# A change to a kernel

A Trainium2 kernel in raw Bass. Each change is traced through the code before it is run; then its result is given, and at the end why.

## The inputs

From the reference program:

~~~python
D_MODEL = 1024
BATCH = 1
SEQ = 512
DEPTH = 2
RET_WIDTH = D_MODEL // 2
RET_HEAD_DIM = 64
RET_HEADS = RET_WIDTH // RET_HEAD_DIM
DIFF_WIDTH = D_MODEL - RET_WIDTH
DIFF_HEAD_DIM = 64
DIFF_V_DIM = 2 * DIFF_HEAD_DIM
DIFF_HEADS = DIFF_WIDTH // DIFF_V_DIM
MIX_WIDTH = RET_WIDTH + DIFF_WIDTH
D_IN_PROJ = 4 * RET_WIDTH + 3 * DIFF_WIDTH
D_FF = -(-8 * D_MODEL // (3 * 256)) * 256
CHUNK = 128
Q_BLOCK = 128
EPS = 1e-6
CTX_LEN = 256
GRID_W = 64
N_MIXERS = 3
HEAD_DIM = 64
N_HEADS = D_MODEL // HEAD_DIM
N_KV_HEADS = max(1, N_HEADS // 4)
NA_WIN_H = 8
NA_WIN_W = 16
NA_QCOLS = 16
NA_KCOLS = NA_QCOLS + NA_WIN_W
SWA_RADIUS = 128
ROPE_THETA = 10000.0
D_FF_2 = ((8 * D_MODEL // 3 + 127) // 128) * 128
CONV_W = 3
RMS_EPS = 1e-6
NEG_INF = -1e30
N_LAYERS_NA = (DEPTH + N_MIXERS - 1) // N_MIXERS
N_LAYERS_SWA = (DEPTH + N_MIXERS - 2) // N_MIXERS
N_LAYERS_GA = (DEPTH + N_MIXERS - 3) // N_MIXERS
_drawn_inputs = setup_inputs
def setup_inputs(seed=0):
    out = dict(first_inputs(seed))
    for name, value in second_inputs(seed + 1).items():
        if name != "x":
            out[name + "_2"] = value
    return out
def setup_inputs(seed=0):
    import zlib
    import numpy as np
    out = dict(_drawn_inputs(seed))
    spreads = {}
    factors = {'ret_norm_g': 4.442,
     'dq_norm_g': 4.166,
     'dk_norm_g': 4.032,
     'lambda_q1': 2.861,
     'diff_norm_g': 3.921,
     'ffn_norm_g': 2.939,
     'ctx_2': 3.268,
     'b_mod_2': 3.475,
     'g_attn_2': 8.0,
     'g_ffn_2': 8.0,
     'na_g_q_2': 8.0,
     'na_g_k_2': 8.0,
     'na_rpb_2': 8.0,
     'swa_g_q_2': 8.0,
     'swa_g_k_2': 21.518,
     'swa_sink_2': 8.0,
     'ffn_conv_b_2': 8.0}
    for name, (base, spread) in spreads.items():
        noise = np.random.default_rng([zlib.crc32(name.encode()), seed]).standard_normal(out[name].shape)
        drawn = base * np.exp(spread * noise) if base else spread * noise
        out[name] = jnp.asarray(drawn.astype(out[name].dtype))
    for name, factor in factors.items():
        out[name] = (out[name] * factor).astype(out[name].dtype)
    return out
~~~

## The kernel

This version passes the check below. Parts that the changes do not touch are left out, as marked.

~~~python
from contextlib import ExitStack
import concourse.bass as bass
from concourse import mybir
import numpy as np
P = 128
D = 1024
KT = D // P
S = 512
C = 256
T2 = S + C
DEPTH = 2
HD = 64
D_FF = 2816
FT = D_FF // P
FH = FT // 2
# ... lines 16 to 42 left out
IDENT, ROT, PACK, SPREAD64, PACKX = 0, 1, 2, 3, 5
MOD_UNITS = 2 * DEPTH * 48
# ... lines 45 to 61 left out
def chunks(T):
    if T == S:
        return [(g, r, g * P + HD * r, S * (g // 2) + P * (g % 2) + HD * r) for r in range(2) for g in (0, 2, 1, 3)]
    return [(g, r, at_, at_) for r in range(4) for g in (0, 2, 1, 3) if g < 2 or r < 2
            for at_ in [2 * P * g + HD * r if g < 2 else S + P * (g - 2) + HD * r]]
def schedule():
# ... lines 68 to 80 left out
    def proj(weight, first, units, T, tile0, func="copy"):
# ... lines 82 to 90 left out
    def hidden(kind, weight, first, T, layer, half):
# ... lines 92 to 94 left out
    for l in range(DEPTH):
# ... lines 96 to 103 left out
        for half in range(2):
            hidden("glu", "w_gu", 44 * l + 22 * half, S, l, half)
            resid("w_down", 16 * l + 8 * half, S, None, FH)
# ... lines 107 to 114 left out
    for half in range(2):
        hidden("conv", "w_up2", 22 * half, T2, 0, half)
        resid("w_down2", 8 * half, T2, (0, 5), FH)
# ... lines 118 to 126 left out
    for half in range(2):
        hidden("conv", "w_up2", 44 + 22 * half, S, 1, half)
        resid("w_down2", 16 + 8 * half, S, (1, 5), FH)
    add("end")
    for ph, after in zip(phases, phases[1:]):
        after["fresh"] = ph if "weight" in after and ph["kind"] in POOL_TILES else None
        ph["norm_T"] = after["T"] if after["kind"] in ("late", "norm") else None
    return phases
def ahead(phases):
    out, moved = [], None
    for n, ph in enumerate(phases):
        if "weight" in ph:
            out.append(dict(ph, pairs=(1, ph["units"] // 2)) if ph is moved else ph)
            moved = None
        else:
            if moved is None and ph["kind"] != "end":
# ... lines 143 to 146 left out
def segments(T, at=S):
    segs = [(0, 0, S, 0)]
    if T == T2:
        segs.append((S, at, C, 1))
    return segs
# ... lines 152 to 159 stand in the diff
def build(nc, d, out):
    phases = schedule()
    total_units = phases[-1]["unit0"]
    rope_hn0 = next(p["hn0"] for p in phases if p.get("weight") == "swa_qkv")
    def roped(ph):
        return ph["kind"] == "normed" and ph["weight"] == "swa_qkv" and ph["T"] == S
    with ExitStack() as stack:
        def sem(name):
            return stack.enter_context(nc.semaphore(name))
        top = [nc.sbuf_base]
        names = [0]
        def at(offset, shape, dt=F32, name="t"):
            names[0] += 1
            return nc.alloc_sbuf_tensor_at(f"{name}{names[0]}", shape, dt, offset=offset)
        def nbytes(shape):
            n = 4
            for s in shape[1:]:
                n *= s
            return (n + LINE - 1) // LINE * LINE
        def sb(name, shape, dt=F32):
            t = at(top[0], shape, dt, name)
            top[0] += nbytes(shape)
            return t
        class Area:
            def __init__(self, offset, size):
                self.offset, self.end = offset, offset + size
            def __call__(self, name, shape, dt=F32):
                t = at(self.offset, shape, dt, name)
                self.offset += nbytes(shape)
# ... lines 189 to 193 left out
        wide_size = nbytes([P, 24, T2])
# ... lines 195 to 200 left out
        w_raw = [sb(f"w_raw{i}", [P, UNIT]) for i in range(2)]
        w_hi = [sb(f"w_hi{i}", [P, UNIT], F32R) for i in range(2)]
        w_lo = [sb(f"w_lo{i}", [P, UNIT], F32R) for i in range(2)]
        small = sb("small", [P, NSMALL])
# ... lines 205 to 210 stand in the diff
        zero1 = sb("zero1", [P, 1])
        eps1 = sb("eps1", [P, 1])
        lgam = sb("lgam", [P, DEPTH * 16 + 2])
        lam = sb("lam", [P, 16])
# ... lines 215 to 225 left out
        temp_size = 4 * nbytes([P, 4 + ACTW])
# ... lines 227 to 230 left out
        proj1 = at(wide_at, [P, 28, S], F32, "proj1")
        wide = Area(wide_at, wide_size)
        a_hi = wide("a_hi", [P, FH, ACTW], F32R)
        a_lo = wide("a_lo", [P, FH, ACTW], F32R)
        conv_z = wide("conv_z", [P, ACTW])
        wide = Area(wide_at, wide_size)
        b_hi = wide("b_hi", [P, FH, S], F32R)
        b_lo = wide("b_lo", [P, FH, S], F32R)
        wide = Area(wide_at, wide_size)
        n_xn = [wide(f"n_xn{i}", [P, T2]) for i in range(4)]
        lam_vec = wide("lam_vec", [P, DEPTH * 4, HD])
        lam_prod = wide("lam_prod", [P, HD])
        spare = at(wide_at + 2 * nbytes([P, FH, S]), [P, 6, S], F32R, "spare")
        wide = Area(wide_at + nbytes([P, 28, S]), wide_size - nbytes([P, 28, S]))
# ... lines 245 to 247 left out
        temp = Area(temp_at, temp_size)
        u_pad = [temp(f"u_pad{i}", [P, 4 + ACTW]) for i in range(2)]
        conv_y = [temp(f"conv_y{i}", [P, ACTW]) for i in range(2)]
        temp = Area(temp_at, temp_size)
# ... lines 252 to 257 stand in the diff
        hn_hi, hn_lo = temp("hn_hi", [P, 4 * P], F32R), temp("hn_lo", [P, 4 * P], F32R)
        temp = Area(temp_at, temp_size)
        r_dpos, r_dneg, d_dist = temp("r_dpos", [P, STRIP]), temp("r_dneg", [P, STRIP]), temp("d_dist", [P, STRIP])
        r_mid = temp("r_mid", [P, 2, P])
        x_rs = [temp("x_rs0", [P, P]), at(h_at + h_size // 2 - nbytes([P, P]), [P, P], name="x_rs1")]
        temp = Area(temp_at, temp_size)
        glu_g = temp("glu_g", [P, S])
        glu_a = temp("glu_a", [P, S])
        area = Area(h_at, h_size // 2 - nbytes([P, P]))
# ... lines 267 to 269 left out
        d_bias = [at(wide_at + nbytes([P, 28, S]) + nbytes([P, D]), [P, STRIP], name="d_bias0"),
# ... lines 271 to 276 left out
        tile_size, early_size = nbytes([P, T2]), EARLY * nbytes([P, T2])
# ... lines 278 to 281 left out
        n_vs = [at(mask0_at, [P, 9, P], name="n_vs0"), area("n_vs1", [P, 9, P])]
        n_bias = at(temp_at, [P, 2, 3, S], name="n_bias")
        early_size = (EARLY - 1) * tile_size + nbytes([P, S])
# ... lines 285 to 287 left out
        wide = Area(wide_at + nbytes([P, 12, T2]), wide_size - nbytes([P, 12, T2]))
# ... lines 289 to 293 left out
        ps = stack.enter_context(nc.psum_tensor("ps", [P, 8 * 512], F32))
        acc = [ps[:, 1024 * i:1024 * i + 1024] for i in range(2)]
        sums = [ps[:, 2048 + 1024 * i:3072 + 1024 * i] for i in range(2)]
# ... lines 297 to 302 left out
        def spread_out(T):
            if T == S:
                return sums[0].rearrange("p (a n) -> p a n", a=2)[:, :, 0:2 * P]
            return sums[0][:, 0:T].rearrange("p (a n) -> p a n", a=2)
        def h_tile(part, kind, k):
            h = (h_hi, h_lo)[part]
# ... lines 309 to 312 left out
            return spare[:, 3 * part + k - 4, :]
        def like(ap, kind, k):
            return ap.rearrange("p (a n) -> p a n", a=2) if kind == "glu" and k < 4 else ap
        n_packed = bank(7, HD)
# ... lines 317 to 327 left out
        n_sq_ready, n_sum, n_std = sem("n_sq_ready"), sem("n_sum"), sem("n_std")
        n_recip, n_cast, n_xn_ready, n_scaled, n_added = sem("n_recip"), sem("n_cast"), sem("n_xn_ready"), sem("n_scaled"), sem("n_added")
        h_hi_ready = sem("h_hi_ready")
        n_xn_part, h_hi_part = sem("n_xn_part"), sem("h_hi_part")
        h_pool, h_dve = sem("h_pool"), sem("h_dve")
        x_in = [sem(f"x_in{i}") for i in range(4)]
        gains_in, n_rb, glu_silu, glu_scaled = sem("gains_in"), sem("n_rb"), sem("glu_silu"), sem("glu_scaled")
# ... lines 335 to 340 stand in the diff
        conv_zero, glu_hi = sem("conv_zero"), sem("glu_hi")
        x_scored, x_masked, x_summed, x_r_taken = sem("x_scored"), sem("x_masked"), sem("x_summed"), sem("x_r_taken")
        x_strip, x_mask = sem("x_strip"), sem("x_mask")
        d_scored, d_biased, d_exped, d_scale = sem("d_scored"), sem("d_biased"), sem("d_exped"), sem("d_scale")
# ... lines 345 to 372 left out
        def pairs(eng, ph, body, peel=False):
# ... lines 374 to 382 left out
        def dyn(i):
            return bass.ds(i, 1)
        def by_columns(ap):
            return ap.rearrange("p a (b r c) -> p (a b) r c", b=8, c=8)
        def from_rows(ap):
            return ap.rearrange("p (r b c) -> p b r c", b=8, c=8)
        def mat(i):
            return mats[:, i, :]
        N_INPUTS = 16 * 2
        @block.sync
        def _(sp):
            sp.dma_start(small[:, 0:GAINS], d["small"][:, 0:GAINS]).then_inc(gains_in, 16)
            def weights(ph):
                u0 = ph["unit0"]
                def block(i, first):
                    if not first:
                        sp.wait_ge(mod_step, i * 2 + u0)
                    else:
                        sp.wait_ge(x_in[3], 16)
                    sp.dma_start(mod_w[:].rearrange("p (a n) -> p a n", a=1),
                                 d["w_mod"][bass.ds(i + u0 // 2, 1)].rearrange("a p n -> p a n")
                                 ).then_inc(mod_loaded, 16)
                def body(i, first):
                    for par in range(2):
                        if not first:
                            sp.wait_ge(w_lo_ready, i * 2 + (u0 + par - 1))
# ... lines 409 to 413 left out
                        if u0 == 0 and par == 0 and i >= 2:
                            block(i - 1, False)
                    if u0 == 0:
                        if first or i == ph["units"] // 2 - 1:
                            block(i, first)
                    elif u0 < MOD_UNITS:
                        block(i, False)
                if u0 == 0:
# ... lines 422 to 431 left out
            for ph in ahead(phases):
# ... lines 433 to 436 left out
                if roped(ph):
                    weights(dict(ph, pairs=(0, 2)))
                    sp.wait_ge(n_xn_ready, KT * (ph["norm0"] - 2 * DEPTH))
# ... lines 440 to 459 left out
        def _(pool):
            def split(ph):
                u0, cols = ph["unit0"], ph["K"] * P
                def body(i, first):
                    for par in range(2):
                        pool.wait_ge(w_hi_ready, i * 2 + (u0 + par + 1))
                        pool.tensor_tensor(w_lo[par][:, 0:cols], w_raw[par][:, 0:cols],
                                           w_hi[par][:, 0:cols].bitcast(F32), ALU.subtract).then_inc(w_lo_ready, 1)
# ... lines 468 to 478 left out
            def mix(ph):
# ... lines 480 to 500 left out
                for k in POOL_TILES["mix"]:
# ... lines 502 to 505 left out
                    pool.tensor_tensor(h_lo[:, k, 0:S], proj1[:, 8 + k if k < 4 else k - 4, :],
                                       h_hi[:, k, 0:S].bitcast(F32), ALU.subtract).then_inc(h_pool, 1)
            def lo_tiles(ph, source, T):
                for k in POOL_TILES[ph["kind"]]:
                    pool.wait_ge(h_hi_ready, 8 * ph["h0"] + k + 1)
                    if ph["kind"] == "norm":
                        pool.wait_ge(n_scaled, 3 * (ph["norm0"] - 2 * DEPTH) + k // 2)
# ... lines 513 to 518 stand in the diff
                    for i in range(4):
                        split(dict(ph, pairs=(i, i + 1)))
                        if i:
                            rope(2 * i - 2)
                            rope(2 * i - 1)
# ... lines 524 to 532 left out
                    lo_tiles(ph, lambda k: n_xn[k % 4][:, 0:ph["T"]], ph["T"])
# ... lines 534 to 536 left out
                    lo_tiles(ph, lambda k: proj[:, k, 0:ph["T"]], ph["T"])
        @block.tensor
        def _(pe):
            def tile_ready(ph, k):
                if ph["K"] == FH:
                    pe.wait_ge(a_lo_ready, BEGUN + ph["glu0"] + ph["conv0"] - FH + k + 1)
                elif ph["fresh"]:
                    wait_lo(pe, ph["fresh"], k)
            def unit(ph, i, par, first, beside=None, order=None):
                u0, K = ph["unit0"], ph["K"]
                hidden = ph["K"] == FH
                hi, lo = (h_hi, h_lo) if not hidden else (b_hi, b_lo) if u0 < MOD_UNITS else (a_hi, a_lo)
                segs = segments(ph["T"], CTX_AT if hidden else S)
                pe.wait_ge(w_lo_ready, i * 2 + (u0 + par + 1))
                if not first:
                    pe.wait_ge(acc_free, i * 2 + (u0 + par - 1))
                order = order or range(K)
                for at_, k in enumerate(order):
                    if isinstance(i, int) and i + par == 0:
                        tile_ready(ph, k)
                    for w, r, begin, end in ((w_hi, hi, at_ == 0, False), (w_hi, lo, False, False),
                                             (w_lo, hi, False, at_ == K - 1)):
                        if ph["kind"] == "glu":
                            last = pe.matmul(like(acc[par][:, 0:S], "glu", k), w[par][:, k * P:k * P + P],
                                             h_tile(0 if r is hi else 1, "glu", k), start=begin, stop=end)
                            continue
                        for to, frm, n, _ in segs:
# ... lines 564 to 567 left out
                    if beside is not None:
# ... lines 569 to 574 left out
                else:
                    pe.wait_ge(n_taken, 16)
            def fresh_pair(ph, first):
                u0, K = ph["unit0"], ph["K"]
# ... lines 579 to 585 stand in the diff
                        pe.wait_ge(w_lo_ready, u0 + par + 1)
                        if ph["fresh"] and ph["fresh"]["kind"] == "fin2":
                            attention_out(ph, par)
                        elif not first:
                            pe.wait_ge(acc_free, u0 + par - 1)
                    if par == 0 and hidden:
                        tile_ready(ph, k)
                    elif in_parts and step == 0:
                        pe.wait_ge(h_hi_part, ph["fresh"]["norm0"] - 2 * DEPTH + 1)
                    elif par == 0:
                        pe.wait_ge(h_hi_ready, KT * ph["fresh"]["h0"] + k + 1)
                    for w, r, begin, end in ((w_hi, hi, k == 0, False), (w_lo, hi, False, False),
                                             (w_hi, lo, False, k == K - 1)):
                        if par == 0 and r is lo and not hidden:
                            tile_ready(ph, k)
                        if ph["kind"] == "glu":
                            last = pe.matmul(like(acc[par][:, 0:S], "glu", k), w[par][:, k * P:k * P + P],
                                             h_tile(0 if r is hi else 1, "glu", k), start=begin, stop=end)
# ... lines 604 to 611 left out
                    if late and step == (9 if first else 5):
                        pack_norm(ph["fresh"])
                    if late and step == (13 if first else 9):
# ... lines 615 to 621 left out
            def turn_swa_v(kv):
                for t in range(6):
                    last = pe.transpose(ps[:, 2 * S * kv + t * P:2 * S * kv + t * P + P],
                                        proj[:, 10 + kv, t * P:t * P + P], mat(IDENT))
                last.then_inc(s_v_turned, 1)
            def score_swa(s):
# ... lines 628 to 635 left out
                for frm, end, to in parts:
                    for hd in range(2):
                        half = slice(HD * hd, HD * hd + HD)
                        last[hd] = pe.matmul(sums[hd][:, to:to + end - frm], proj[half, tile, b * P:b * P + P],
                                             proj[half, 8 + tile // 4, frm:end], start=True, stop=True)
# ... lines 641 to 659 left out
            def na_scores():
                def score(s):
# ... lines 662 to 668 left out
                    else:
                        parts = ((slice(S + (b - 4) * P, S + (b - 3) * P), slice(S, T2), 0),)
                    for queries, keys, to in parts:
                        for hd in range(2):
                            half = slice(HD * hd, HD * hd + HD)
                            last[hd] = pe.matmul(bank(4 + 2 * (s % 2) + hd)[:, to:to + 2 * P], proj[half, j, queries],
                                                 proj[half, 8 + j, keys], start=True, stop=True)
# ... lines 676 to 678 left out
            def plain_units(ph):
                tail = ends[0]
                ends[0] = None
                def body(i, first):
                    if isinstance(i, int) and i == 0 and tail is None:
# ... lines 684 to 699 left out
                pairs(pe, ph, body, ph["fresh"] is not None or ph["K"] == FH or tail is not None)
            def pack(T):
                w0 = packed(T)
                return [pe.matmul(hn_packed[32 * g:32 * g + 32, 0:2 * w0].rearrange("p (a n) -> p a n", a=2),
                                  mats[:, PACK, 0:32], hn_sq[:, :, frm:frm + w], start=True, stop=True)
                        for g, frm, w, _, _, _ in groups(T)]
            def spread(T, pars):
                order = groups(T)
                for pair in (order[0:2], order[2:4]):
                    for part in (hn_hi, hn_lo):
                        for g, _, _, to, frm, w in pair:
                            half = slice(g // 2 * HD, g // 2 * HD + HD)
                            if len(pars) == 2:
                                bank_ = ps[:, 2048 + S * (g // 2):2048 + S * (g // 2) + S].rearrange("p (a n) -> p a n", a=2)
                                out_ = bank_[:, :, P * (g % 2):P * (g % 2) + P]
                                of = part[half, 0:2 * P].rearrange("p (a n) -> p a n", a=2)
                            else:
                                if pars[0]:
                                    to, frm = (to + 2 * S if to < S else to + 2 * P), frm + packed(T)
                                out_, of = ps[:, 2048 + to:2048 + to + w], part[half, frm:frm + w]
                            last = pe.matmul(out_, spread_r[half, g % 2, :], of, start=part is hn_hi, stop=part is hn_lo)
                            if part is hn_lo:
                                last.then_inc(hn_cast, len(pars))
            def pack_chunks(square, T, begin, end):
                last = {g: r for g, r, _, _ in chunks(T)}
# ... lines 725 to 734 stand in the diff
                for mm in pack(T):
                    mm.then_inc(hn_sum, 2)
            def head_casts(ph, i):
                pe.wait_ge(hn_recip, i + (ph["hn0"] // 2 + 1))
# ... lines 739 to 745 left out
            def normed_units(ph):
# ... lines 747 to 752 left out
                def pair(i):
# ... lines 754 to 760 left out
                if roped(ph):
                    for i in range(1, n // 2):
                        pair(i)
                elif n > 2:
                    pair(1)
                    with pe.Fori(2, n // 2) as i:
                        pair(i)
# ... lines 768 to 773 left out
            def pack_norm(ph):
                n0, T = ph["norm0"], ph["T"]
                if n0 == 0:
                    pe.wait_ge(mats_in, 16)
                pe.wait_ge(n_added, (KT - 1) * (n0 + 1))
                pack_chunks(n_sum_sq, T, True, False)
                pe.wait_ge(n_sq_ready, KT * n0 + KT - 1)
                pack_chunks(n_sq[0], T, False, False)
                pe.wait_ge(n_sq_ready, KT * n0 + KT)
                for mm in pack_chunks(n_sq[1], T, False, True):
# ... lines 784 to 789 stand in the diff
                halves_ = (slice(0, HD), slice(HD, P))
                def score_r(s):
                    j, b = divmod(s, 4)
                    if s:
                        pe.wait_ge(x_masked, 32 * l + 2 * s)
                    for hd, half in enumerate(halves_):
                        pe.matmul(bank(hd), proj1[half, 12 + j, b * P:b * P + P], proj1[half, 8 + j, :],
                                  start=True, stop=True).then_inc(x_scored, 1)
                def score_d(s):
# ... lines 799 to 801 left out
                    for m, half in enumerate(halves_):
                        pe.matmul(bank(2 + m), proj1[half, j, b * P:b * P + P], proj1[half, 4 + j, :],
                                  start=True, stop=True).then_inc(d_scored, 1)
                def values_r(s):
# ... lines 806 to 811 left out
                    for hd, half in enumerate(halves_):
                        pe.matmul(bank(4)[half, :], r_vs[j % 2][:, b, half], r_sc[s % 2][:, hd, :],
                                  start=(b == 0), stop=(b == 3)).then_inc(x_summed, 1)
                def turn_d(s):
# ... lines 816 to 823 left out
                    for c in range(4):
                        last = pe.transpose(bank(6)[:, c * P:c * P + P], d_s[s % 3][:, 0, c * P:c * P + P], mat(IDENT))
# ... lines 826 to 922 left out
            def na(ph):
                score = na_scores()
                def turn_v(j, part):
                    if part:
                        pe.wait_ge(n_v_kept, 3 * j + part)
# ... lines 928 to 942 left out
                def values(s):
# ... lines 944 to 953 left out
                    for c, v in enumerate(tiles):
                        for hd in range(2):
                            half = slice(HD * hd, HD * hd + HD)
# ... lines 957 to 973 left out
            def swa(ph):
# ... lines 975 to 986 left out
                def values(s):
# ... lines 988 to 992 left out
                    for c, v in enumerate(tiles):
                        for hd in range(2):
                            half = slice(HD * hd, HD * hd + HD)
# ... lines 996 to 1028 left out
        def _(act):
            for q in range(4):
                act.dma_start(xT[:, 2 * q:2 * q + 2, 0:S], d["x"][:, 2 * q:2 * q + 2, :]).then_inc(x_in[q], 16)
            act.dma_start(mats[:], d["mats"]).then_inc(mats_in, 16)
# ... lines 1033 to 1043 left out
            def decays():
                act.wait_ge(constants_in, 16)
                act.activation(lgam[:, 0:DEPTH * 16], col("decay", 0, DEPTH * 16), ACT.Exp).then_inc(lam_exp, 1)
# ... lines 1047 to 1049 left out
            def units_of(ph, body, peel=0):
                n, u0 = ph["units"] // 2, ph["unit0"]
                k_next = next((p["K"] for p in phases if p.get("weight") and p["unit0"] == u0 + 2 * n), None)
                same = n if k_next == ph["K"] else n - 1
                def pair(i, K):
# ... lines 1055 to 1071 left out
            def root(ph):
                act.wait_ge(n_sum, ph["chunk0"] + len(chunks(ph["T"])))
                act.activation(n_rs[:], n_packed, ACT.Sqrt, bias=eps1[:]).then_inc(n_std, 1)
            def late_end(ph, split):
                n0 = ph["norm0"]
# ... lines 1077 to 1079 left out
                act.wait_ge(n_added, (KT - 1) * (n0 + 1))
# ... lines 1081 to 1099 left out
            def resid(ph):
                T, n0 = ph["norm_T"], ph["norm0"]
                if T == T2:
                    act.wait_ge(ctx_in, 16)
                if T is not None:
                    act.activation(stats[:, 20:21], eps1[:], ACT.Sqrt).then_inc(table_in, 1)
                    act.wait_ge(table_in, n0 + 2)
                late = T is not None and ph["unit0"] < MOD_UNITS and ph["unit0"] + KT < MOD_UNITS
                def body(i, split):
                    for par in range(2):
# ... lines 1110 to 1114 left out
                        if T is not None:
                            act.wait_ge(acc_free, i * 2 + (ph["unit0"] + par + 1))
                            if not (isinstance(i, int) and i == 0):
                                act.wait_ge(n_added, i * 2 + ((KT - 1) * n0 + par))
# ... lines 1119 to 1123 left out
            def norm(ph):
                n0, T = ph["norm0"], ph["T"]
                root(ph)
                for k in range(KT):
# ... lines 1128 to 1130 left out
                    for to, _, w, c in segments(T):
                        if T == T2 and k == 0 and c == 0:
                            act.wait_ge(n_xn_part, n0 - 2 * DEPTH + 1)
                            shifted(h_hi[:, 0, 0:S], 0, S, 0).then_inc(h_hi_part, 1)
                            continue
                        act.wait_ge(n_xn_ready, KT * (n0 - 2 * DEPTH) + k + 1)
# ... lines 1137 to 1229 left out
            def conv(ph):
                n0, T = ph["conv0"], ph["T"]
                W = ACTW if T == T2 else S
                act.wait_ge(acc_free, ph["unit0"])
                def hi(f):
                    act.wait_ge(conv_step, BEGUN + f * 7 + (7 * n0 + 7))
                    act.activation(a_hi[:, dyn(f), 0:W], row(conv_z[:, 0:W]), ACT.Copy).then_inc(conv_hi, 1)
                def body(f, split):
                    first = isinstance(f, int) and f == 0
                    for par in range(2):
                        act.wait_ge(mm_done, f * 2 + (ph["unit0"] + par + 1))
                        split(par)
                        act.wait_ge(conv_step, BEGUN + 7 * n0 if first else BEGUN + f * 7 + (7 * n0 + 3 * par - 4))
# ... lines 1243 to 1247 left out
                    act.wait_ge(conv_step, BEGUN + f * 7 + (7 * n0 + 3))
# ... lines 1249 to 1332 left out
            def na(ph):
                def keep_v(j, part):
                    act.wait_ge(n_v_turned, 3 * j + part + 1)
# ... lines 1336 to 1433 left out
        def _(dve):
# ... lines 1435 to 1439 left out
            dve.memset(lgam[:, DEPTH * 16:], 0.0).then_inc(ready, 1)
# ... lines 1441 to 1443 left out
            def setup():
                dve.wait_ge(constants_in, 16)
                dve.wait_ge(loaded, N_INPUTS)
                for l in range(DEPTH):
# ... lines 1448 to 1453 left out
                for name, i, n in (("g_dqk", 0, 4), ("g_dqk", 8, 4), ("g_na", 0, 8), ("g_swa", 0, 8)):
                    dve.tensor_scalar(col(name, i, n), col(name, i, n), HD ** -0.5, None, ALU.mult).then_inc(lam_step, 1)
                dve.tensor_scalar(col("sink", 0, 16), col("sink", 0, 16), -1.0, None, ALU.mult).then_inc(lam_step, 1)
                dve.wait_ge(lam_step, 9)
            def decays():
                dve.wait_ge(lam_exp, 2)
                for l in range(DEPTH):
                    init = 0.8 - 0.6 * float(np.exp(-0.3 * l))
                    dve.scalar_tensor_tensor(out=lam[:, 8 + l:9 + l], in0=lam[:, 4 + 2 * l:5 + 2 * l], scalar=init,
                                             in1=lam[:, 5 + 2 * l:6 + 2 * l], op0=ALU.add, op1=ALU.subtract
# ... lines 1464 to 1468 left out
            def modulation(i, u0):
                first = isinstance(i, int) and i == 0 and u0 == 0
                dve.wait_ge(silu_c_ready, 1)
                dve.wait_ge(mod_loaded, i * 16 + (8 * u0 + 16))
                if not first:
                    dve.wait_ge(mod_kept, i + u0 // 2)
                    dve.wait_ge(mod_step, i * 2 + u0)
                dve.tensor_tensor_reduce(mod_junk[:], mod_w[:], silu_c[:, 0, :], 1.0, 0.0, ALU.mult, ALU.add,
                                         mod_sum[:, 0:1]).then_inc(mod_step, 1)
                dve.wait_ge(mod_step, i * 2 + (u0 + 1))
                dve.tensor_tensor_reduce(mod_junk[:], mod_w[:], silu_c[:, 1, :], 1.0, 0.0, ALU.mult, ALU.add,
                                         mod_sum[:, 1:2]).then_inc(mod_step, 1)
                dve.wait_ge(mod_step, i * 2 + (u0 + 2))
                dve.tensor_copy(mod[:].rearrange("p l s k c -> p (l s k c)")[:, bass.ds(i * 2 + u0, 2)],
                                mod_sum[:]).then_inc(mod_kept, 1)
            def modulation_pairs(ph):
                if ph["unit0"] < MOD_UNITS:
                    with dve.Fori(0, ph["units"] // 2) as i:
                        modulation(i, ph["unit0"])
            def modulation_end():
                dve.wait_ge(mod_kept, DEPTH * 48)
# ... lines 1490 to 1495 stand in the diff
                        dve.scalar_tensor_tensor(
                            out=gs[:, l, w].rearrange("p k c -> p (k c)"),
# ... lines 1498 to 1508 stand in the diff
                def normed(k):
                    if k >= 4:
                        wait_lo(dve, ph, k - 4)
                    for to, _, w, c in segments(T):
# ... lines 1513 to 1517 left out
                        else:
                            last = dve.scalar_tensor_tensor(
                                out=n_xn[k % 4][:, to:to + w], in0=xT[:, k, to:to + w], scalar=gain,
                                in1=sums[0][:, to:to + w], op0=ALU.mult, op1=ALU.mult)
# ... lines 1522 to 1524 left out
                def lo(k):
                    dve.wait_ge(h_hi_ready, KT * g + k + 1)
                    for to, _, w, c in segments(T):
                        last = dve.scalar_tensor_tensor(
                            out=h_lo[:, k, to:to + w], in0=n_xn[k % 4][:, to:to + w],
                            scalar=shift(k, c),
                            in1=h_hi[:, k, to:to + w].bitcast(F32), op0=ALU.add, op1=ALU.subtract)
# ... lines 1532 to 1541 left out
            def lo_late(ph, k):
                kind = "glu" if ph["which"] == "ffn" else "normed"
                dve.wait_ge(h_hi_ready, KT * ph["h0"] + k + 1)
                dve.scalar_tensor_tensor(out=h_tile(1, kind, k), in0=like(xT[:, k, 0:S], kind, k),
                                         scalar=col("g_" + ph["which"], KT * ph["layer"] + k),
                                         in1=h_tile(0, kind, k).bitcast(F32), op0=ALU.mult, op1=ALU.subtract
                                         ).then_inc(h_dve, 1)
            def late(ph):
                n0 = ph["norm0"]
# ... lines 1551 to 1559 stand in the diff
                        lo_late(ph, 2 * q + 1)
                        for k in (2 * q, 2 * q + 1):
                            if k < KT - 2:
                                dve.wait_ge(n_sq_ready, k + 1)
# ... lines 1564 to 1570 stand in the diff
                dve.wait_ge(n_rb, ph["norm0"])
            def take_proj(ph):
                inverted(ph)
                def take(i, par):
# ... lines 1575 to 1584 left out
            def head_norm(ph):
# ... lines 1586 to 1601 left out
                def invert(i):
                    dve.wait_ge(hn_std, i + (h0 // 2 + 1))
                    n = 2 * packed(T)
                    dve.reciprocal(hn_rs[:, 0:n], hn_rs[:, 0:n]).then_inc(hn_inv, 1)
                    dve.wait_ge(hn_inv, i + (h0 // 2 + 1))
                    dve.tensor_copy(hn_hi[:, 0:n], hn_rs[:, 0:n]).then_inc(hn_high, 1)
                    dve.wait_ge(hn_high, i + (h0 // 2 + 1))
                    dve.tensor_tensor(hn_lo[:, 0:n], hn_rs[:, 0:n], hn_hi[:, 0:n].bitcast(F32), ALU.subtract
                                      ).then_inc(hn_recip, 1)
                def scale(i, par):
# ... lines 1612 to 1614 left out
                    if T == S:
                        last = dve.scalar_tensor_tensor(
                            out=halves(tile(i, par)), in0=halves(tile(i, par)), scalar=gain,
                            in1=sums[0].rearrange("p (a n) -> p a n", a=2)[:, :, 2 * P * par:2 * P * par + 2 * P],
# ... lines 1619 to 1622 left out
                    else:
                        for frm, n, at_ in ((0, S, 3072), (S, C, 2048 + T2)):
                            part = dst[:, bass.ds(i * 2 + (ph["tile0"] + 1), 1), frm:frm + n]
                            last = dve.scalar_tensor_tensor(out=part, in0=part, scalar=gain, in1=row(ps[:, at_:at_ + n]),
# ... lines 1627 to 1661 left out
            def resid(ph):
                T, n0 = ph["norm_T"], ph["norm0"]
# ... lines 1664 to 1666 left out
                late = after["kind"] == "late"
# ... lines 1668 to 1670 left out
                def body(i, first):
                    if ph["unit0"] < MOD_UNITS:
                        modulation(i, ph["unit0"])
                    for par in range(2):
                        dve.wait_ge(mm_done, i * 2 + (ph["unit0"] + par + 1))
                        for to, _, n, c in segments(ph["T"]):
# ... lines 1677 to 1679 left out
                            else:
                                l, part = ph["gate"]
# ... lines 1682 to 1686 left out
                        if T is not None and not (isinstance(i, int) and i * 2 + par in (0, KT - 1)):
                            before = (KT - 1) * n0 + par
                            dve.wait_ge(n_sq_ready, i * 2 + (KT * n0 + par))
# ... lines 1690 to 1706 left out
            def glu(ph):
                n0 = ph["glu0"]
                inverted(ph)
                with dve.Fori(0, FH) as f:
                    modulation(f, ph["unit0"])
                    dve.wait_ge(mm_done, f * 2 + (ph["unit0"] + 1))
                    dve.wait_ge(a_lo_ready, BEGUN + f + n0)
                    dve.tensor_tensor(glu_g[:], acc[0][:, 0:S], rb[:], ALU.mult).then_inc(acc_free, 1)
                    dve.wait_ge(glu_silu, f + (n0 + 1))
                    dve.tensor_tensor(glu_g[:], glu_g[:], rb[:], ALU.mult).then_inc(glu_scaled, 1)
                    dve.wait_ge(mm_done, f * 2 + (ph["unit0"] + 2))
                    dve.wait_ge(glu_scaled, f + (n0 + 1))
                    dve.tensor_tensor(glu_a[:], acc[1][:, 0:S], glu_g[:], ALU.mult).then_inc(acc_free, 1)
                    dve.wait_ge(glu_hi, f + (n0 + 1))
                    dve.tensor_tensor(b_lo[:, bass.ds(f, 1), :], row(glu_a[:]),
                                      b_hi[:, bass.ds(f, 1), :].bitcast(F32), ALU.subtract).then_inc(a_lo_ready, 1)
            def conv(ph):
                n0, T, l = ph["conv0"], ph["T"], ph["layer"]
# ... lines 1725 to 1729 left out
                def taps(f, par):
                    def tap(j):
                        return dcol("conv", f * 8 + (((l * FT + ph["half"] * FH) * 2 + par) * 4 + j))
                    for j in range(3):
                        y, u = conv_y[par][:, 0:W], u_pad[par][:, 1 + j:1 + j + W]
                        if j == 0:
                            dve.wait_ge(acc_free, f * 2 + (ph["unit0"] + par + 1))
                            dve.wait_ge(conv_zero, 6 * (n0 // FH + 1))
# ... lines 1738 to 1743 left out
                def lo(f):
                    dve.wait_ge(conv_hi, f + (n0 + 1))
                    dve.tensor_tensor(a_lo[:, bass.ds(f, 1), 0:W], row(conv_z[:, 0:W]),
                                      a_hi[:, bass.ds(f, 1), 0:W].bitcast(F32), ALU.subtract).then_inc(a_lo_ready, 1)
                def body(f):
# ... lines 1749 to 1752 left out
                    dve.wait_ge(conv_gate, f + (n0 + 1))
                    dve.wait_ge(conv_step, BEGUN + f * 7 + (m + 6))
                    dve.wait_ge(a_lo_ready, BEGUN + f + (ph["glu0"] + n0))
# ... lines 1756 to 1761 left out
            def mix(ph):
# ... lines 1763 to 1786 left out
                def probs(s):
                    dve.wait_ge(d_exped, 32 * l + 2 * s + 2)
                    dve.reciprocal(x_inv1[:, s:s + 1], x_sum[:, s, 1:2]).then_inc(d_scale, 1)
# ... lines 1790 to 1793 left out
                    dve.scalar_tensor_tensor(out=d_s[s % 3][:, 0, :], in0=d_s[s % 3][:, 1, :], scalar=x_ratio[:, s:s + 1],
                                             in1=d_s[s % 3][:, 0, :], op0=ALU.mult, op1=ALU.subtract).then_inc(d_probs, 1)
# ... lines 1796 to 1801 left out
                def invert(batch):
                    dve.wait_ge(f_std, 2 * l + batch + 1)
                    dve.reciprocal(x_rs[batch][:], x_rs[batch][:]).then_inc(f_recip, 1)
# ... lines 1805 to 1815 left out
                def lo(k):
# ... lines 1817 to 1822 left out
                    dve.tensor_tensor(h_lo[:, k, 0:S], proj1[:, 8 + k if k < 4 else k - 4, :],
                                      h_hi[:, k, 0:S].bitcast(F32), ALU.subtract).then_inc(h_dve, 1)
# ... lines 1825 to 1845 left out
            def lo_tile(ph, n):
                dve.wait_ge(h_hi_ready, KT * ph["h0"] + n + 1)
                dve.tensor_tensor(h_lo[:, n, 0:ph["T"]], proj[:, n, 0:ph["T"]],
                                  h_hi[:, n, 0:ph["T"]].bitcast(F32), ALU.subtract).then_inc(h_dve, 1)
# ... lines 1850 to 1857 left out
            def na(ph):
# ... lines 1859 to 1872 left out
                def probs(s):
                    w, at_ = S if s % 6 < 4 else C, 6 * (s % 3)
                    dve.wait_ge(n_exped, 2 * s + 2)
                    dve.reciprocal(stats[:, at_ + 4:at_ + 6], stats[:, at_ + 2:at_ + 4]).then_inc(n_recip2, 1)
# ... lines 1877 to 1910 left out
            def swa(ph):
# ... lines 1912 to 1928 left out
                def probs(s):
                    w, at_ = width(s), 6 * (s % 3)
                    dve.wait_ge(s_exped, 2 * s + 2)
                    dve.reciprocal(stats[:, at_ + 4:at_ + 6], stats[:, at_ + 2:at_ + 4]).then_inc(s_recip, 1)
# ... lines 1933 to 1985 left out
def constants():
# ... lines 1987 to 1990 left out
    mats = np.zeros((P, 6, P), np.float32)
# ... lines 1992 to 2005 left out
    before = np.where(k >= p, 0.0, NEG)
    after = np.where(k <= p, 0.0, NEG)
# ... lines 2008 to 2017 left out
def lay_out(i):
    def units(w):
        L, K, N = w.shape
# ... lines 2021 to 2082 left out
    for n, (_, width) in SMALL.items():
# ... lines 2084 to 2100 left out
~~~

## The check

Each version is built for the chip and then run in the instruction-level simulator with its race detector on. The run must end, and the outputs must be finite and agree with the reference within bounds. A version can fail by a data race, a semaphore race, a deadlock, NaN or inf, wrong values, a read of memory that it has not written, or a refusal by the build. The simulator fills memory that was never written with NaN and refuses most reads of bytes that still belong to an earlier tile.

## Change 1, to the kernel above

~~~diff
--- before.py
+++ after.py
@@ -152,8 +152,9 @@
 def alternate(lag):
     return [(0, k) for k in range(lag)] + [pk for k in range(lag, KT) for pk in ((0, k), (1, k - lag))] + \
         [(1, k) for k in range(KT - lag, KT)]
-LATE_LAST = [(0, k) for k in range(FH - 1)] + [(1, k) for k in range(5)] + [(0, FH - 1)] + \
-    [(1, k) for k in range(5, FH)]
+def last_behind(lag):
+    return [(0, k) for k in range(FH - 1)] + [(1, k) for k in range(lag)] + [(0, FH - 1)] + \
+        [(1, k) for k in range(lag, FH)]
 STEPS = 16
 EARLY = 3
 FRESH_ORDER = [0, 1, 2, 4, 5, 3, 6, 7]
@@ -205,6 +206,7 @@
         mats_at = top[0]
         mats = sb("mats", [P, 6, P])
         spread_r = at(mats_at + SPREAD64 * nbytes([P, P]), [P, 2, P], F32R, "spread_r")
+        ident_r = at(mats_at + IDENT * nbytes([P, P]), [P, P], F32R, "ident_r")
         mod = sb("mod", [P, DEPTH, 6, KT, 2])
         gs = sb("gs", [P, DEPTH, 2, KT, 2])
         mod_sum = sb("mod_sum", [P, 2])
@@ -252,6 +254,7 @@
         n_sq = [temp(f"n_sq{i}", [P, T2]) for i in range(2)]
         n_sum_sq = temp("n_sum_sq", [P, T2])
         n_rs = temp("n_rs", [P, HD])
+        n_hi, n_lo = temp("n_hi", [P, HD], F32R), temp("n_lo", [P, HD], F32R)
         temp = Area(temp_at, temp_size)
         hn_sq = temp("hn_sq", [P, 2, T2])
         hn_rs = temp("hn_rs", [P, 4 * P])
@@ -335,6 +338,7 @@
         constants_in, mats_in, table_in = sem("constants_in"), sem("mats_in"), sem("table_in")
         hn_sq_ready, hn_sum, hn_std = sem("hn_sq_ready"), sem("hn_sum"), sem("hn_std")
         hn_recip, hn_cast, hn_out = sem("hn_recip"), sem("hn_cast"), sem("hn_out")
+        n_inv, n_high, ident_ready = sem("n_inv"), sem("n_high"), sem("ident_ready")
         hn_inv, hn_high, spread_ready = sem("hn_inv"), sem("hn_high"), sem("spread_ready")
         a_lo_ready = sem("a_lo_ready")
         conv_step, conv_gate, conv_hi = sem("conv_step"), sem("conv_gate"), sem("conv_hi")
@@ -513,6 +517,7 @@
                     pool.tensor_tensor(h_lo[:, k, 0:T], source(k), h_hi[:, k, 0:T].bitcast(F32), ALU.subtract
                                        ).then_inc(h_pool, 1)
             pool.wait_ge(mats_in, 16)
+            pool.tensor_copy(ident_r[:], mats[:, IDENT, :]).then_inc(ident_ready, 1)
             pool.tensor_copy(spread_r[:], mats[:, SPREAD64:SPREAD64 + 2, :]).then_inc(spread_ready, 1)
             for ph in ahead(phases):
                 if roped(ph):
@@ -579,7 +584,7 @@
                 hidden, late = K == FH, ph["fresh"] and ph["fresh"]["kind"] == "late"
                 hi, lo = (h_hi, h_lo) if not hidden else (b_hi, b_lo) if u0 < MOD_UNITS else (a_hi, a_lo)
                 segs = segments(ph["T"], CTX_AT if hidden else S)
-                order = LATE_LAST if hidden else alternate(KT if late else 6 if ph["T"] == S else 3)
+                order = last_behind(0 if u0 < MOD_UNITS else 4 if ph["T"] == S else 5) if hidden else alternate(KT if late else 6 if ph["T"] == S else 3)
                 in_parts = ph["T"] == T2 and bool(ph["fresh"]) and ph["fresh"]["kind"] == "norm"
                 for step, (par, k) in enumerate(order):
                     if k == 0:
@@ -725,10 +730,16 @@
                 return [pe.matmul(n_packed[32 * g:32 * g + 32, :], mats[:, PACK, 32 - r:64 - r], square[:, frm:frm + HD],
                                   start=begin and r == 0, stop=end and r == last[g]) for g, r, frm, _ in chunks(T)]
             def spread_chunks(T):
-                for g, r, _, to in chunks(T):
-                    half = slice(g // 2 * HD, g // 2 * HD + HD)
-                    pe.matmul(sums[0][:, to:to + HD], mats[half, IDENT, 32 * g + r:32 * g + r + 1].broadcast_to([HD, P]),
-                              n_rs[half, :], start=True, stop=True).then_inc(n_cast, 1)
+                order = chunks(T)
+                for pair in zip(order[0::2], order[1::2]):
+                    for part in (n_hi, n_lo):
+                        for g, r, _, to in pair:
+                            half = slice(g // 2 * HD, g // 2 * HD + HD)
+                            last = pe.matmul(sums[0][:, to:to + HD],
+                                             ident_r[half, 32 * g + r:32 * g + r + 1].broadcast_to([HD, P]),
+                                             part[half, :], start=part is n_hi, stop=part is n_lo)
+                            if part is n_lo:
+                                last.then_inc(n_cast, 1)
             def head_sums(ph, i):
                 T = ph["T"]
                 pe.wait_ge(hn_sq_ready, i * 2 + (ph["hn0"] + 2))
@@ -784,6 +795,8 @@
                     mm.then_inc(n_sum, 1)
             def spread_norm(ph):
                 pe.wait_ge(n_recip, ph["norm0"] + 1)
+                if ph["norm0"] == 0:
+                    pe.wait_ge(ident_ready, 1)
                 spread_chunks(ph["T"])
             def mix(ph):
                 l = ph["layer"]
@@ -1490,6 +1503,7 @@
                 dve.tensor_tensor(mod[:].rearrange("p l s k c -> p (l s k c)"),
                                   mod[:].rearrange("p l s k c -> p (l s k c)"),
                                   col("b_mod", 0, DEPTH * 96), ALU.add).then_inc(mod_ready, 1)
+            def modulation_gains():
                 dve.wait_ge(mod_ready, 1)
                 for l in range(DEPTH):
                     for w, name in enumerate(("g2_attn", "g2_ffn")):
@@ -1498,11 +1512,19 @@
                             in0=mod[:, l, 1 + 3 * w].rearrange("p k c -> p (k c)"), scalar=1.0,
                             in1=col(name, 16 * l, 16), op0=ALU.add, op1=ALU.mult).then_inc(mod_ready, 1)
                 dve.wait_ge(mod_ready, 5)
+            def invert(n0):
+                dve.wait_ge(n_std, n0 + 1)
+                dve.reciprocal(n_rs[:], n_rs[:]).then_inc(n_inv, 1)
+                dve.wait_ge(n_inv, n0 + 1)
+                dve.tensor_copy(n_hi[:], n_rs[:]).then_inc(n_high, 1)
+                dve.wait_ge(n_high, n0 + 1)
+                dve.tensor_tensor(n_lo[:], n_rs[:], n_hi[:].bitcast(F32), ALU.subtract).then_inc(n_recip, 1)
             def norm(ph):
                 n0, T, g = ph["norm0"], ph["T"], ph["h0"]
                 w_i = 0 if ph["which"] == "attn" else 1
-                dve.wait_ge(n_std, n0 + 1)
-                dve.reciprocal(n_rs[:], n_rs[:]).then_inc(n_recip, 1)
+                invert(n0)
+                if n0 == 2 * DEPTH:
+                    modulation_gains()
                 dve.wait_ge(n_cast, ph["chunk0"] + len(chunks(T)))
                 def shift(k, c):
                     return mod[:, ph["layer"], 3 * w_i, k, c:c + 1]
@@ -1551,9 +1573,6 @@
                 if n0 == 0:
                     dve.wait_ge(gains_in, 16)
                     dve.memset(n_sum_sq[:, 0:S], 0.0).then_inc(n_added, 1)
-                def invert():
-                    dve.wait_ge(n_std, n0 + 1)
-                    dve.reciprocal(n_rs[:], n_rs[:]).then_inc(n_recip, 1)
                 if n0 == 0:
                     for q in range(KT // 2):
                         lo_late(ph, 2 * q)
@@ -1564,7 +1583,7 @@
                                 dve.wait_ge(n_added, k + 1)
                                 dve.tensor_tensor(n_sum_sq[:, 0:S], n_sum_sq[:, 0:S], n_sq[k % 2][:, 0:S], ALU.add
                                                   ).then_inc(n_added, 1)
-                invert()
+                invert(n0)
                 dve.wait_ge(n_cast, ph["chunk0"] + len(chunks(S)))
                 dve.tensor_copy(halves(row(rb[:])), spread_out(S)).then_inc(n_rb, 1)
             def inverted(ph):
~~~

### Trace

1. Hunks in order.
- `last_behind(lag)` replaces `LATE_LAST`; it orders the (par, k) steps of a hidden pair.
- `ident_r` is an F32R name over slot IDENT of `mats`.
- `n_hi`, `n_lo`, [P, 64] F32R, go into the temp area after `n_rs`.
- Semaphores `n_inv`, `n_high`, `ident_ready` are added.
- Pool copies `mats[:, IDENT, :]` into `ident_r`.
- `fresh_pair` takes lag 0, 4 or 5.
- `spread_chunks` becomes two F32R matmuls per chunk, issued in pairs of chunks, into `sums[0]` (ps columns 2048 to 3071, banks 4 and 5).
- `spread_norm` waits for `ident_ready` at norm 0.
- `modulation_gains` leaves the modulation end and runs in `norm` when n0 == 4.
- DVE `invert(n0)` is shared: reciprocal, high part, low part; `n_recip` moves to the last of the three.

2. `last_behind`, FH = 11. Lag 0 gives (0,0)..(0,9), (0,10), (1,0)..(1,10). Lag 5 equals the old list; lag 4 moves one step. Each par still meets k = 0 first (`start=k == 0`) and k = 10 last (stop), 11 steps each. Does lag 0 make tile 10 wait on something from par 1? Tiles come from `a_lo_ready` of the previous hidden phase, whose matmuls precede these on the queue. The two accumulators are ps 0 to 1023 and 1024 to 2047, different banks. No cycle.

3. `ident_r`: who writes it and who reads slot IDENT meanwhile? Pool does `pool.wait_ge(mats_in, 16)` and then copies in place; 0 and 1 survive rounding. PE's first read under the new name is after `if ph["norm0"] == 0: pe.wait_ge(ident_ready, 1)`. The printed transposes by `mat(IDENT)` serve mixers, which come after norm 0 in PE's program. Norm 0's `pack_norm` reads slot PACK only. Closed by the `ident_ready` wait.

4. Space: T2 = 768, so two `n_sq` take 6144 bytes, `n_sum_sq` 3072, `n_rs` 256, and the new pair 512: 9984 in all. The head-norm layout of the same area takes 6144 + 3 × 2048 = 12288 and fits. The new bytes overlap `hn_hi`, which DVE itself writes; DVE waits `n_cast` for every chunk before moving on, so PE has read `n_lo` by then.

5. `invert(n0)`: reciprocal increments `n_inv` to n0+1, then a wait; copy increments `n_high`, then a wait; subtract increments `n_recip`. Same-engine reads after writes are each fenced, as the Trainium skill's Vector page requires. The new waits count one per norm, for both `late` and `norm`. The local `invert` of `head_norm` and `mix` shadow it with their own bodies. PE waits `n_recip` ≥ n0+1, by which time `n_hi` and `n_lo` are both written. Counts hold.

6. `modulation_gains`: `gs` is written before the scale in the first `norm`, n0 = 4 = 2·DEPTH, ending in `dve.wait_ge(mod_ready, 5)`. It still precedes the printed consumer, DVE's `normed`. Nothing printed waits for 5 earlier on another engine.

7. `spread_chunks`, T = S. `chunks(S)` yields for r = 0: g0 at 0, g2 at 512, g1 at 128, g3 at 640; for r = 1: 64, 576, 192, 704. `zip(order[0::2], order[1::2])` pairs (0, 512), (128, 640), (64, 576), (192, 704). Each pair has one chunk in bank 4 and one in bank 5. The sequence is hi A (start), hi B (start), lo A, lo B. The second start clears bank 5 only, so lo A adds in bank 4. Good for all four pairs.

8. T = T2. The filter `if g < 2 or r < 2` drops g2 and g3 for r = 2, 3. Destinations:
- r = 0: g0 0, g2 512, g1 256, g3 640.
- r = 1: g0 64, g2 576, g1 320, g3 704.
- r = 2: g0 128, g1 384.
- r = 3: g0 192, g1 448.

Twelve chunks, six pairs. The first four alternate banks 4 and 5. Pair five is (128, 384) and pair six (192, 448): both members are below 512, so both lie in bank 4.

9. Does the shared bank matter? Each output covers all 128 partitions, so all four quadrants. The Trainium skill's PSUM page states that a `first_mm` matmul clears the written-bits of its whole 2 KiB bank over the quadrants it writes, and that a matmul without it overwrites where the bit is clear. Pair five by hand:
- hi of g0, start=True: columns 128–191 of bank 4 hold the high part, bits set.
- hi of g1, start=True: clears every bit of bank 4, writes 384–447, sets those bits.
- lo of g0, start=False: bits of 128–191 are clear, so the low part overwrites the high part.
- lo of g1: bits set, adds properly.

Pair six does the same to 192–255. Columns 128–255 of `sums[0]` end with only `n_lo`, the rounding remainder of 1/rms. Columns finished in earlier pairs lose bits but not data, and nothing accumulates on them again.

10. Is a T2 norm actually run, and does it reach an output? `hidden("conv", "w_up2", 22 * half, T2, 0, half)` and ACT's `if T == T2 and k == 0 and c == 0` show such norms. DVE's `normed` multiplies `xT[:, k, to:to + w]` by `sums[0][:, to:to + w]`, so tokens 128 to 255 get normalised values near zero, leaving about the shift alone. Queries, keys, values and the FFN of those 128 image tokens go wrong and the residual carries it to the output. The values stay finite: a remainder times a finite x. `n_cast` still gets its twelve increments, so nothing hangs.

11. Is this also a race? All these matmuls are on PE in program order; DVE reads after all twelve increments. No unordered access.

12. Weighing: waits, space, rounding and step order hold. The clearing of an open group's bits in pairs five and six occurs on every schedule, at the first norm over 768 columns. The forecast is finite but wrong values; a builder refusal of overlapping open groups is a lesser possibility that no printed line supports.

Verdict before the run: it gives wrong values (chance of passing: 4 in 100).

### Result

The version read memory that it had not written, or went out of bounds.

~~~text
RuntimeError: Attempt to read data for sbuf tensor mats11_59 (id: 16) accessed memory that's potentially conflicting with
  - ident_r13_61 (line 174, 
~~~

## Trying a fix

The message, cut after "(line 174,", says that a read through `mats` (mats11_59, id 16) met bytes that belong to `ident_r` (ident_r13_61). `ident_r` lies over slot IDENT, and Pool's added copy hands those bytes to it at the start. Later reads by the old name, such as `mat(IDENT)` in the transposes, are refused; equal values and step 3's order do not help. `spread_r` shares slots too, but no other printed line reads those through `mats`. One repair is to give `ident_r` bytes that no `mats` reader touches. Readers in left-out lines likely exist, so redirecting `mat` may miss some. The norm's temp area has room; DVE can refill it in each `invert`. Step 9's clearing in pairs five and six is a second fault, mended by issuing those chunks singly.

~~~diff
--- before.py
+++ after.py
@@ -207,5 +207,4 @@
         mats = sb("mats", [P, 6, P])
         spread_r = at(mats_at + SPREAD64 * nbytes([P, P]), [P, 2, P], F32R, "spread_r")
-        ident_r = at(mats_at + IDENT * nbytes([P, P]), [P, P], F32R, "ident_r")
         mod = sb("mod", [P, DEPTH, 6, KT, 2])
         gs = sb("gs", [P, DEPTH, 2, KT, 2])
@@ -256,4 +255,5 @@
         n_rs = temp("n_rs", [P, HD])
         n_hi, n_lo = temp("n_hi", [P, HD], F32R), temp("n_lo", [P, HD], F32R)
+        ident_r = temp("ident_r", [P, P], F32R)
         temp = Area(temp_at, temp_size)
         hn_sq = temp("hn_sq", [P, 2, T2])
@@ -518,5 +518,4 @@
                                        ).then_inc(h_pool, 1)
             pool.wait_ge(mats_in, 16)
-            pool.tensor_copy(ident_r[:], mats[:, IDENT, :]).then_inc(ident_ready, 1)
             pool.tensor_copy(spread_r[:], mats[:, SPREAD64:SPREAD64 + 2, :]).then_inc(spread_ready, 1)
             for ph in ahead(phases):
@@ -732,5 +731,5 @@
             def spread_chunks(T):
                 order = chunks(T)
-                for pair in zip(order[0::2], order[1::2]):
+                for pair in [order[n:n + 2] for n in range(0, 8, 2)] + [[c] for c in order[8:]]:
                     for part in (n_hi, n_lo):
                         for g, r, _, to in pair:
@@ -796,6 +795,5 @@
             def spread_norm(ph):
                 pe.wait_ge(n_recip, ph["norm0"] + 1)
-                if ph["norm0"] == 0:
-                    pe.wait_ge(ident_ready, 1)
+                pe.wait_ge(ident_ready, ph["norm0"] + 1)
                 spread_chunks(ph["T"])
             def mix(ph):
@@ -1516,4 +1514,5 @@
                 dve.wait_ge(n_std, n0 + 1)
                 dve.reciprocal(n_rs[:], n_rs[:]).then_inc(n_inv, 1)
+                dve.tensor_copy(ident_r[:], mats[:, IDENT, :]).then_inc(ident_ready, 1)
                 dve.wait_ge(n_inv, n0 + 1)
                 dve.tensor_copy(n_hi[:], n_rs[:]).then_inc(n_high, 1)
~~~

Slot IDENT stays with `mats`, so every reader by that name is served. `ident_r` takes bytes 9984 to 10496 of the temp area, below the 12288 of the head-norm layout. PE waits for one `ident_ready` per norm, and DVE's `n_cast` wait covers PE's reads before the next refill. Four pairs keep separate banks; the last four T2 chunks finish one by one. The remaining risk is a left-out user of those temp bytes, or a later fault of the change. Chance of passing: 77 in 100.

The patched version passed the check.

The check now passes, though the patched version was not run on a chip. No run tested the two repairs apart, so neither is proven alone. The patch cures both faults: the layout ends the refusal, and the single chunks end the clearing. It gives up Pool's one-time copy for a DVE copy at every norm, and the interleaving of the same-bank pairs. That left-out readers use slot IDENT was a guess; sending `mat(IDENT)` to `ident_r` was another possible mend.

## Why change 1 failed

The check's stated rule decides: it refuses most reads of bytes that still belong to an earlier tile. The message names `ident_r`, which Pool had written over slot IDENT, against a read through `mats`, and a wait does not change whose the bytes are. The message as printed does not show which read through `mats` was refused. Before the change `spread_chunks` read `mats[half, IDENT, ...]`, so slot IDENT had one name. For this fault only the checker objects, since the copy puts an identity's zeros and ones back in place. The PSUM fault follows step 9's rule; the refusal came before it could show.

The trace in hindsight. Step 3 went wrong. It met the right lines, "The printed transposes by `mat(IDENT)` serve mixers", and "Closed by the `ident_ready` wait". It assumed that a semaphore settles who may read the bytes, and checked the rounding, the order and the first read under the new name. The reads left under `mats` were not tested against the stated rule on another tile's bytes. The older overlay shows the pattern: after its copy, the printed head-norm matmul in `spread` takes `spread_r[half, g % 2, :]`, not `mats`.

Steps 7 to 9 recount the PSUM fault correctly. Step 12 forecast "finite but wrong values" and the verdict wrong values, and both missed this refusal, which stopped the run first; the only refusal they weighed was one by the builder over open groups.

To carry over. When a change lays a second tile name over bytes and writes through it, list every later read under the old name, helper functions included, and look for a new write under that name before it. Sharing bytes is not itself the fault: the patched `ident_r` shares its bytes with the head-norm tiles and passes, because it is written again before each norm reads it. A semaphore that orders the write does not satisfy the checker's ownership rule.
